# Reworked opening phase: first norm's sum of squares moved from GpSimd to the Vector engine, first input-projection units spread over four PSUM banks

A Trainium2 kernel in raw Bass, reviewed for correctness before it was run.

## The reference

~~~python
import jax, jax.numpy as jnp
from jax import lax
import numpy as np
D_MODEL = 2048
BATCH = 1
SEQ = 512
DEPTH = 1
D_PLE = 256
RMS_EPS = 1e-6
POOL_WINDOWS = (2, 4, 8, 16)
N_POOL_GROUPS = 4
POOL_GROUP_DIM = 128
D_POOL = N_POOL_GROUPS * POOL_GROUP_DIM
N_HEADS = 12
QK_NOPE_DIM = 128
QK_ROPE_DIM = 64
QK_HEAD_DIM = QK_NOPE_DIM + QK_ROPE_DIM
V_HEAD_DIM = 128
Q_LORA_RANK = 512
KV_LORA_RANK = 512
D_ATTN = N_HEADS * V_HEAD_DIM
ROPE_THETA = 10000.0
Q_BLOCK = 128
D_MIX = D_POOL + D_ATTN
D_IN = D_POOL + Q_LORA_RANK + KV_LORA_RANK + QK_ROPE_DIM
PEER_HEADS = 8
PEER_N_KEYS = 128
PEER_N_EXPERTS = PEER_N_KEYS * PEER_N_KEYS
PEER_TOPK = 16
PEER_HALF_DIM = 128
PEER_QUERY_DIM = 2 * PEER_HALF_DIM
PEER_TOKEN_CHUNK = 128
PEER_V_SCALE = 0.5
kernel_name = "hymba_pool_mla_peer_block"
def rmsnorm(x, g):
    xf = x.astype(jnp.float32)
    y = xf * lax.rsqrt(jnp.mean(xf * xf, axis=-1, keepdims=True) + RMS_EPS)
    return (y * g.astype(jnp.float32)).astype(x.dtype)
def rope_tables(positions):
    inv_freq = ROPE_THETA ** (-jnp.arange(0, QK_ROPE_DIM, 2, dtype=jnp.float32) / QK_ROPE_DIM)
    ang = positions.astype(jnp.float32)[..., None] * inv_freq
    return jnp.cos(ang), jnp.sin(ang)
def apply_rope(x, cos, sin):
    half = x.shape[-1] // 2
    x1, x2 = x[..., :half], x[..., half:]
    c = cos.astype(x.dtype)
    s = sin.astype(x.dtype)
    return jnp.concatenate([x1 * c - x2 * s, x2 * c + x1 * s], axis=-1)
def pool_mixer(xp, pool_w, pool_scale):
    b, s, _ = xp.shape
    xg = xp.astype(jnp.float32).reshape(b, s, N_POOL_GROUPS, POOL_GROUP_DIM)
    csum = jnp.cumsum(xg, axis=1)
    t = jnp.arange(s)
    outs = []
    for gi, w in enumerate(POOL_WINDOWS):
        c = csum[:, :, gi]
        lag = jnp.pad(c[:, :s - w], ((0, 0), (w, 0), (0, 0)))
        cnt = jnp.minimum(t + 1, w).astype(jnp.float32)[None, :, None]
        outs.append((c - lag) / cnt - xg[:, :, gi])
    pooled = jnp.stack(outs, axis=2).astype(xp.dtype)
    mixed = jnp.einsum('bsgc,gcd->bsgd', pooled, pool_w).reshape(b, s, D_POOL)
    return mixed * pool_scale
def mla_attention(q_c, kv_c, k_r, q_norm_g, w_uq, kv_norm_g, w_ukv, cos, sin):
    b, s, _ = q_c.shape
    q = (rmsnorm(q_c, q_norm_g) @ w_uq).reshape(b, s, N_HEADS, QK_HEAD_DIM)
    q_nope = q[..., :QK_NOPE_DIM]
    q_rope = apply_rope(q[..., QK_NOPE_DIM:], cos[:, :, None], sin[:, :, None])
    kv = (rmsnorm(kv_c, kv_norm_g) @ w_ukv).reshape(b, s, N_HEADS, QK_NOPE_DIM + V_HEAD_DIM)
    k_nope = kv[..., :QK_NOPE_DIM]
    v = kv[..., QK_NOPE_DIM:]
    k_rope = apply_rope(k_r, cos, sin)
    scale = QK_HEAD_DIM ** -0.5
    outs = []
    for qb in range(s // Q_BLOCK):
        q0 = qb * Q_BLOCK
        kend = q0 + Q_BLOCK
        sc = (jnp.einsum('bqhd,bkhd->bhqk', q_nope[:, q0:kend], k_nope[:, :kend])
              + jnp.einsum('bqhr,bkr->bhqk', q_rope[:, q0:kend], k_rope[:, :kend]))
        sc = sc.astype(jnp.float32) * scale
        causal = jnp.arange(kend)[None, :] <= (q0 + jnp.arange(Q_BLOCK))[:, None]
        sc = jnp.where(causal, sc, jnp.float32(-1e30))
        pr = jax.nn.softmax(sc, axis=-1).astype(v.dtype)
        outs.append(jnp.einsum('bhqk,bkhd->bqhd', pr, v[:, :kend]))
    o = jnp.concatenate(outs, axis=1)
    return o.reshape(b, s, D_ATTN)
def peer_ffn(xn, wq, sub_keys, u, v):
    b, s, d = xn.shape
    t = b * s
    xt = xn.reshape(t, d)
    q = (xt @ wq).reshape(t, PEER_HEADS, 2, PEER_HALF_DIM)
    sc = jnp.einsum('thpc,hpnc->thpn', q, sub_keys).astype(jnp.float32)
    top_v, top_i = lax.top_k(sc, PEER_TOPK)
    kk = PEER_TOPK * PEER_TOPK
    cand_v = (top_v[:, :, 0, :, None] + top_v[:, :, 1, None, :]).reshape(t, PEER_HEADS, kk)
    cand_id = (top_i[:, :, 0, :, None] * PEER_N_KEYS + top_i[:, :, 1, None, :]).reshape(t, PEER_HEADS, kk)
    best_v, best_pos = lax.top_k(cand_v, PEER_TOPK)
    expert = jnp.take_along_axis(cand_id, best_pos, axis=-1)
    gate = jax.nn.softmax(best_v, axis=-1).astype(xn.dtype)
    n_chunks = t // PEER_TOKEN_CHUNK
    def chunk_fn(args):
        xc, ec, gc = args
        hc = jnp.einsum('cd,chkd->chk', xc, u[ec])
        ac = gc * jax.nn.gelu(hc)
        return jnp.einsum('chk,chkd->cd', ac, v[ec])
    out = lax.map(chunk_fn, (
        xt.reshape(n_chunks, PEER_TOKEN_CHUNK, d),
        expert.reshape(n_chunks, PEER_TOKEN_CHUNK, PEER_HEADS, PEER_TOPK),
        gate.reshape(n_chunks, PEER_TOKEN_CHUNK, PEER_HEADS, PEER_TOPK)))
    return out.reshape(b, s, d)
def setup_inputs(seed: int = 0) -> dict:
    key = jax.random.key(seed)
    ks = jax.random.split(key, 24)
    f32 = jnp.float32
    nrm = lambda k, shape, sc: jax.random.normal(k, shape, f32) * sc
    gain = lambda k, shape: 1.0 + 0.02 * jax.random.normal(k, shape, f32)
    L = DEPTH
    return {
        "x": jax.random.normal(ks[0], (BATCH, SEQ, D_MODEL), f32),
        "p": jax.random.normal(ks[1], (DEPTH, BATCH, SEQ, D_PLE), f32),
        "positions": jnp.broadcast_to(jnp.arange(SEQ, dtype=jnp.int32), (BATCH, SEQ)),
        "mix_norm_g": gain(ks[2], (L, D_MODEL)),
        "w_in": nrm(ks[3], (L, D_MODEL, D_IN), D_MODEL ** -0.5),
        "pool_w": nrm(ks[4], (L, N_POOL_GROUPS, POOL_GROUP_DIM, POOL_GROUP_DIM), POOL_GROUP_DIM ** -0.5),
        "pool_scale": gain(ks[5], (L, D_POOL)),
        "q_norm_g": gain(ks[6], (L, Q_LORA_RANK)),
        "w_uq": nrm(ks[7], (L, Q_LORA_RANK, N_HEADS * QK_HEAD_DIM), Q_LORA_RANK ** -0.5),
        "kv_norm_g": gain(ks[8], (L, KV_LORA_RANK)),
        "w_ukv": nrm(ks[9], (L, KV_LORA_RANK, N_HEADS * (QK_NOPE_DIM + V_HEAD_DIM)), KV_LORA_RANK ** -0.5),
        "w_o": nrm(ks[10], (L, D_MIX, D_MODEL), D_MIX ** -0.5),
        "ffn_norm_g": gain(ks[11], (L, D_MODEL)),
        "peer_wq": nrm(ks[12], (L, D_MODEL, PEER_HEADS * PEER_QUERY_DIM), D_MODEL ** -0.5),
        "peer_sub_keys": nrm(ks[13], (L, PEER_HEADS, 2, PEER_N_KEYS, PEER_HALF_DIM), PEER_HALF_DIM ** -0.5),
        "peer_u": nrm(ks[14], (L, PEER_N_EXPERTS, D_MODEL), D_MODEL ** -0.5),
        "peer_v": nrm(ks[15], (L, PEER_N_EXPERTS, D_MODEL), PEER_V_SCALE),
        "ple_norm_g": gain(ks[16], (L, D_MODEL)),
        "ple_w_gate": nrm(ks[17], (L, D_MODEL, D_MODEL), D_MODEL ** -0.5),
        "ple_w_proj": nrm(ks[18], (L, D_PLE, D_MODEL), D_PLE ** -0.5),
        "final_norm_g": gain(ks[19], (D_MODEL,)),
    }
def reference(x, p, positions, mix_norm_g, w_in, pool_w, pool_scale, q_norm_g, w_uq,
              kv_norm_g, w_ukv, w_o, ffn_norm_g, peer_wq, peer_sub_keys, peer_u, peer_v,
              ple_norm_g, ple_w_gate, ple_w_proj, final_norm_g):
    cos, sin = rope_tables(positions)
    h = x
    o1 = D_POOL
    o2 = o1 + Q_LORA_RANK
    o3 = o2 + KV_LORA_RANK
    for i in range(DEPTH):
        z = rmsnorm(h, mix_norm_g[i]) @ w_in[i]
        y_pool = pool_mixer(z[..., :o1], pool_w[i], pool_scale[i])
        y_attn = mla_attention(z[..., o1:o2], z[..., o2:o3], z[..., o3:],
                               q_norm_g[i], w_uq[i], kv_norm_g[i], w_ukv[i], cos, sin)
        h = h + jnp.concatenate([y_pool, y_attn], axis=-1) @ w_o[i]
        h = h + peer_ffn(rmsnorm(h, ffn_norm_g[i]), peer_wq[i], peer_sub_keys[i], peer_u[i], peer_v[i])
        gate = jax.nn.sigmoid(rmsnorm(h, ple_norm_g[i]) @ ple_w_gate[i])
        h = h + gate * (p[i] @ ple_w_proj[i])
    return rmsnorm(h, final_norm_g)
_drawn_inputs = setup_inputs
def setup_inputs(seed=0):
    import zlib
    import numpy as np
    out = dict(_drawn_inputs(seed))
    spreads = {}
    factors = {'pool_scale': 18.488,
     'q_norm_g': 5.738,
     'kv_norm_g': 4.477,
     'ple_norm_g': 64.0,
     'final_norm_g': 8.472,
     'ffn_norm_g': 5.907}
    for name, (base, spread) in spreads.items():
        noise = np.random.default_rng([zlib.crc32(name.encode()), seed]).standard_normal(out[name].shape)
        drawn = base * np.exp(spread * noise) if base else spread * noise
        out[name] = __import__('jax').numpy.asarray(drawn.astype(out[name].dtype))
    for name, factor in factors.items():
        out[name] = (out[name] * factor).astype(out[name].dtype)
    return out
~~~

## The kernel before

This version passed the check below.

Parts that the change does not touch are left out, as marked.

~~~python
from contextlib import ExitStack
import concourse.bass as bass
import numpy as np
from concourse import mybir
F32 = mybir.dt.float32
F32R = mybir.dt.float32r
BF16 = mybir.dt.bfloat16
U32 = mybir.dt.uint32
I32 = mybir.dt.int32
ALU = mybir.AluOpType
ACT = mybir.ActivationFunctionType
AX = mybir.AxisListType
P = 128
T = 512
D = 2048
DC = D // P
TC = T // P
EPS = 1e-6
HEADS = 12
LC = 512 // P
QK = 192
SCALE = QK ** -0.5
WINDOWS = (2, 4, 8, 16)
PH = 8
TOPK = 16
NK = 128
HK = PH * TOPK
TD = 384
TCD = TD // P
D_PLE = 256
U_IN = 0
N_IN = 13
U_HEAD0 = U_IN + N_IN
HEAD_HALF = 6
U_V = U_HEAD0 + 1
N_V = HEADS // 4
U_HEAD = U_V + N_V - 1
U_WO = U_HEAD + HEADS
U_WQ = U_WO + DC
GROUP = 4
N_GROUPS = NK // GROUP
U_ALONE = U_WQ + 2 * PH + 2 * (PH - 1)
ALONE = 11
U_BLOCK = U_ALONE + ALONE
U_PEER = U_WQ + 2 * PH + N_GROUPS
PER_GROUP = 7
N_PEER = PER_GROUP * N_GROUPS
U_PROJ = U_PEER + N_PEER
U_GATE = U_PROJ + 2
C_IDENT, C_IOTA, C_MASK, C_DUP = 0, 128, 256, 384
C_GAIN = 512
G_MIX, G_FFN, G_PLE, G_FIN, G_Q, G_KV, G_POOL = (C_GAIN + o for o in (0, 16, 32, 48, 64, 68, 72))
N_GAIN = 76
TB = 32
N_TB = TD // TB
PUT_TB = P // TB
ONE_TB = N_TB - PUT_TB
OH = 8
ROWS = HK
EARLY = 16
PER_G = 8
G_DOT = (ROWS - EARLY) // PER_G
G_MIX = ROWS // PER_G
def build_block(nc, x_t, p_t, positions, gains, consts, rope_cols, pool_inv, w_in, pool_w, w_head, w_v,
                w_o, w_q, keys, u_t, u_rows, v, w_proj, w_gate, out_t):
    ctx = ExitStack()
    with ctx:
        base = (nc.sbuf_base + 63) // 64 * 64
        h_dram = nc.dram_tensor("spilled_scores", (N_GROUPS, P, TD), F32, kind="Internal").ap()
        g_dram = nc.dram_tensor("gate_matrix", (N_TB, P, NK, TB), F32, kind="Internal").ap()
        def at(name, offset, shape, dtype=F32):
            return nc.alloc_sbuf_tensor_at(name, shape, dtype, offset=base + offset)
        K = 1024
# ... lines 74 to 90 left out
        p_inv = at("p_inv", rest + 2 * K + 352, [P, 4, 16])
        neg_max = at("neg_max", rest + 2 * K + 640, [P, TC])
        row_sum = at("row_sum", rest + 2 * K + 672, [P, TC])
        row_inv = at("row_inv", rest + 2 * K + 704, [P, TC])
        rinv = at("rinv", rest + 3 * K, [P, T])
        table = at("table", rest + 5 * K, [P, T])
        acc = table
        x_rows = at("x_rows", rest + 7 * K, [P, D])
        zeros = x_rows
        expert = at("expert", rest + 15 * K, [P, PH, TOPK], U32)
        gate_rows = at("gate_rows", rest + 15 * K + 512, [P, ROWS])
        dots = at("dots", rest + 16 * K, [P, ROWS])
        mix = at("mix", rest + 16 * K + 512, [P, ROWS])
        ident_r = at("ident_r", rest + 17 * K, [P, P], F32R)
        rinv_col = at("rinv_col", rest + 17 * K + 512, [P, 2])
        z = at("z", h_at, [P, N_IN, T])
        win = [at(f"win{i}", h_at + (26 + 2 * i) * K, [P, T]) for i in range(2)]
        sq_x = at("sq_x", two, [P, DC, T])
        x_acc = at("x_acc", two + 32 * K, [P, T])
        pos_i = at("pos_i", two + 34 * K, [P, T], I32)
        ang = at("ang", two + 36 * K, [P, T])
        turn = at("turn", two + 38 * K, [P, T])
        mask_f = at("mask_f", two + 44 * K, [P, P])
        l_hi = [at(f"l_hi{i}", two + 16 * K * i, [P, LC, T], F32R) for i in range(2)]
        l_lo = [at(f"l_lo{i}", two + 16 * K * i + 8 * K, [P, LC, T], F32R) for i in range(2)]
        sq_l = at("sq_l", two + 32 * K, [P, LC, T])
        rinv_l = at("rinv_l", two + 42 * K, [P, T])
        q_n = at("q_n", two + 32 * K, [P, T])
        q_r = at("q_r", two + 34 * K, [P, T])
        k_n = at("k_n", two + 36 * K, [P, T])
        v_h = [at(f"v_h{i}", two + (38 + 2 * i) * K, [P, TC, P]) for i in range(2)]
        prob_t = at("prob_t", two + 42 * K, [P, TC, T])
        prob = at("prob", two + 50 * K, [P, TC * (TC + 1) // 2, P])
        key_p = at("key_p", two + 55 * K, [P, T])
        key_r = at("key_r", two + 57 * K, [P, T])
        pool_wt = at("pool_wt", two + 59 * K, [P, 4, P])
        dup = at("dup", two + 61 * K, [P, P])
# ... lines 128 to 154 left out
        H = TD * 4
# ... lines 156 to 168 left out
        proj = at("proj", one, [P, DC, T])
        g_pre = at("g_pre", one + 56 * K, [P, T])
        g_sig = at("g_sig", one + 58 * K, [P, T])
        g_mul = at("g_mul", one + 60 * K, [P, T])
        bank = [ctx.enter_context(nc.psum_tensor(f"bank{i}", [P, T], F32)) for i in range(8)]
        def sem(name):
            return ctx.enter_context(nc.semaphore(name))
        raw_loaded = [sem(f"raw_loaded{s}") for s in range(2)]
        hi_ready = sem("hi_ready")
        lo_ready = sem("lo_ready")
        weights_used = sem("weights_used")
        const_in = sem("const_in")
        small_in = sem("small_in")
        x_in = [sem(f"x_in{i}") for i in range(4)]
        consts_done = sem("consts_done")
        x1_hi_ready = sem("x1_hi_ready")
        x1_ready = sem("x1_ready")
        sq_ready = sem("sq_ready")
        pool_step = sem("pool_step")
        win_step = sem("win_step")
        rope_step = sem("rope_step")
        rope_sin = sem("rope_sin")
        stat_sum, stat_var, stat_std, stat_inv = (sem(f"stat_{n}") for n in ("sum", "var", "std", "inv"))
        in_out = sem("in_out")
        lat_sq = sem("lat_sq")
        lat_norm = sem("lat_norm")
        lat_hi = sem("lat_hi")
        lat_ready = sem("lat_ready")
        key_turned = sem("key_turned")
        key_sum = sem("key_sum")
        key_ready = sem("key_ready")
        pooled = sem("pooled")
        pool_mixed = sem("pool_mixed")
        pool_hi = sem("pool_hi")
        x_again = sem("x_again")
        q_done, r_done = sem("q_done"), sem("r_done")
        act_proj = sem("act_proj")
# ... lines 206 to 263 left out
        PER_TOPK = 22
        ROPE_STEPS = 11
        ACC = DC + 1
        def a_slot(m, par):
            return m if m or not par else GROUP
        def head_block(j):
            return j if j < HEAD_HALF else j - HEAD_HALF + 8
        def chunk(tensor, n):
            if isinstance(n, int):
                return tensor[:, n, :]
# ... lines 274 to 290 left out
        def _(sp):
# ... lines 292 to 336 left out
            load_unit(U_WQ, packed(w_q, 0))
            sp.wait_ge(weights_used, U_WQ)
            sp.dma_start(k_all[:, :, :], keys).then_inc(keys_in, 16)
            load_unit(U_WQ + 1, packed(w_q, 1))
# ... lines 341 to 362 left out
            def load_g(g, par):
# ... lines 364 to 366 left out
                sp.dma_start(h_pre[par][:, :], h_dram[g]).then_inc(h_in[par], 16)
            def peer_group(g, par, first=False, last=False):
                if not first:
                    for m in range(1, GROUP - 1):
# ... lines 371 to 399 left out
        def _(pe):
# ... lines 401 to 404 left out
            def half_in(u, s):
                pe.wait_ge(lo_ready, 2 * u + 1 + s)
            def unit(u, slot, out, x_hi, x_lo, before=None, quarter_done=None):
                for b in range(16):
                    if b % 8 == 0:
# ... lines 410 to 412 left out
                    mm = passes(out, b, slot, x_hi(b), x_lo(b), b == 0, b == 15)
                    if b == 15:
                        mm.then_inc(weights_used, 1)
                    if quarter_done and b % 4 == 3:
                        quarter_done(b // 4)
            def all_x1(tensor):
                return lambda b: tensor[:, b, :]
            def all_x2(tensor):
                return lambda b: tensor[:, :, b, :]
            def dense_x2(tensor):
                return lambda b: tensor[:, 0:TCD, b, :]
            def unit_x1(u, slot, k, **more):
                unit(u, slot, bank[k][:, :], all_x1(x1_hi), all_x1(x1_lo), **more)
            def unit_x2(u, slot, k, **more):
                unit(u, slot, tokens(bank[k][:, :]), all_x2(x2_hi), all_x2(x2_lo), **more)
            def unit_dense(u, slot, k, **more):
                unit(u, slot, tokens(bank[k][:, 0:TD]), dense_x2(x2_hi), dense_x2(x2_lo), **more)
            def in_unit(u, slot):
                if not isinstance(u, int) or u >= 2:
                    pe.wait_ge(in_out, u - 1)
                unit_x1(u, slot, slot)
            unit_x1(0, 0, 0, before=lambda b: pe.wait_ge(x1_ready, b + 1))
            def x_sum(quarter):
                if quarter == 1:
                    pe.wait_ge(pool_step, DC - 1)
                    pe.matmul(bank[7][:, :], ones[:, :], x_acc[:, :], start=True, stop=True).then_inc(stat_sum, 1)
            unit_x1(1, 1, 1, quarter_done=x_sum)
            with pe.Fori(1, 3) as i:
                in_unit(2 * i, 0)
                in_unit(2 * i + 1, 1)
            def latent_sum(i):
                pe.wait_ge(lat_sq, i + 1)
                pe.wait_ge(stat_var, i + 1)
                for c in range(LC):
                    mm = pe.matmul(bank[7][:, :], ones[:, :], sq_l[:, c, :], start=(c == 0), stop=(c == LC - 1))
                mm.then_inc(stat_sum, 1)
            latent_sum(0)
            with pe.Fori(0, 2) as i:
                in_unit(2 * i + 6, 0)
                in_unit(2 * i + 7, 1)
            latent_sum(1)
            pe.wait_ge(key_turned, 1)
            pe.matmul(bank[6][:, :], dup[:, :], key_p[:, :], start=True, stop=True).then_inc(key_sum, 1)
            in_unit(10, 0)
            in_unit(11, 1)
            in_unit(12, 0)
            def project(part, u, slot, out, lat):
                for c in range(LC):
# ... lines 461 to 463 left out
                    mm = passes(out[:, :], blk, slot, l_hi[lat][:, c, :], l_lo[lat][:, c, :], c == 0, c == LC - 1)
                mm.then_inc((q_done, r_done, weights_used)[part], 1)
            def scores(hd):
                pe.wait_ge(act_proj, 2 * hd + 2)
# ... lines 468 to 476 left out
            def turn_probs(hd, t):
# ... lines 478 to 480 left out
                elif t >= 2:
                    pe.wait_ge(dve_turned if t == 2 else act_turned, 2 * hd + 1)
                out = bank[6 + t % 2]
                for c in range(t + 1):
# ... lines 485 to 508 left out
            pe.wait_ge(lat_ready, 2 * LC)
            pe.wait_ge(in_out, N_IN)
            project(0, U_HEAD0, U_HEAD0 % 2, bank[0], 0)
            project(1, U_HEAD0, U_HEAD0 % 2, bank[1], 0)
# ... lines 513 to 515 left out
            def values(n):
                slot = (U_V + n) % 2
                for t in range(TC):
# ... lines 519 to 524 left out
                    for c in range(LC):
# ... lines 526 to 531 left out
                        mm = pe.matmul(out, l_lo[1][:, c, ts], hi_c, start=False, stop=(c == LC - 1))
                    mm.then_inc(v_made if t < TC - 1 else weights_used, 1)
            for n in range(N_V - 1):
                values(n)
# ... lines 536 to 572 left out
            pe.wait_ge(acc_step, ACC)
            pe.matmul(bank[7][:, :], ones[:, :], acc[:, :], start=True, stop=True).then_inc(stat_sum, 1)
            unit_x2(U_WQ + 1, (U_WQ + 1) % 2, 1)
            pe.wait_ge(keys_in, 16)
            key_scores(0, 0)
            def spill(n, k, u, slot, quarter_done=None):
                if not isinstance(n, int) or n >= 2:
                    pe.wait_ge(spill_out, n - 1)
# ... lines 581 to 610 left out
            pe.wait_ge(s_ready, 2 * PH - 1)
            pe.matmul(bank[2][:, 0:2], rinv[:, TD:T], ident[:, 0:2], start=True, stop=True).then_inc(col_made, 1)
            for e in range(1, 6):
                alone(e)
# ... lines 615 to 622 left out
            for e in range(6, ALONE):
                alone(e)
            def g_group(q, s, first=False):
                pe.wait_ge(oh_g, q + 1)
                for half in range(2):
# ... lines 628 to 654 left out
            def first_product(u, slot, b, scaled):
                if scaled is not None:
                    pe.wait_ge(e_scaled, scaled)
                unit_dense(u, slot, b)
            def second_product(g, par, q, u, slot, first=False):
                if q == 0:
                    pe.wait_ge(e_ready, GROUP * g + GROUP)
                half_in(u, 0)
                half_in(u, 1)
                for c in range(4):
                    if not (first and q == 0):
                        pe.wait_ge(v_added, 16 * g + 4 * q - 3 + c)
                    for m in range(GROUP):
                        a = a_slot(m, par)
                        mm = passes(bank[2 + c][:, 0:TD], 4 * m + c, slot, a_hi[a][:, :], a_lo[a][:, :],
                                    m == 0, m == GROUP - 1)
                    mm.then_inc(v_done if c < 3 else weights_used, 1)
            def peer_group(g, par, first=False, last=False, turn=False):
                for k, scaled in enumerate((g * GROUP, g * GROUP + 1, g * GROUP + 2)[:2 if last else 3]):
                    first_product(peer_unit(g, k), peer_slot(k, par), (1 + k + par) % 2,
# ... lines 675 to 691 left out
            for n in range(DC):
# ... lines 693 to 695 left out
                if n >= 4:
                    pe.wait_ge(dve_proj_out if n % 2 else act_proj_out, n // 2 - 1)
                elif n >= 2:
                    pe.wait_ge(v_added, 16 * N_GROUPS - 5 + n)
                for c in range(2):
                    mm = passes(bank[n % 4][:, :], b + c, u % 2, pt_hi[:, c, :], pt_lo[:, c, :], c == 0, c == 1)
                mm.then_inc(weights_used if n % 8 == 7 else proj_done, 1)
            pe.wait_ge(x3_ready, DC)
            pe.wait_ge(act_proj_out, DC // 2)
            pe.wait_ge(dve_proj_out, DC // 2)
            unit_x2(U_GATE, U_GATE % 2, 0)
            pe.wait_ge(acc_step, 2 * ACC)
            pe.matmul(bank[7][:, :], ones[:, :], acc[:, :], start=True, stop=True).then_inc(stat_sum, 1)
            unit_x2(U_GATE + 1, (U_GATE + 1) % 2, 1)
            with pe.Fori(1, DC // 2) as i:
# ... lines 711 to 713 left out
            pe.wait_ge(acc_step, 3 * ACC)
            pe.matmul(bank[7][:, :], ones[:, :], acc[:, :], start=True, stop=True).then_inc(stat_sum, 1)
        @block.scalar
        def _(act):
            def hi(u, slot, halves=(0, 1), n=8):
                for s in halves:
                    act.wait_ge(raw_loaded[s], 16 * u + 16)
                    if s == 0 and not (isinstance(u, int) and u < 2):
                        act.wait_ge(weights_used, u - 1)
                    act.activation(w_hi[slot][:, 8 * s:8 * s + n, :], raw[s][:, 0:n, :], ACT.Copy)\
                       .then_inc(hi_ready, 1)
            def alone():
                act.wait_ge(small_in, 16)
            def std(k, buf):
                act.wait_ge(stat_var, k + 1)
                act.activation(buf[:, :], buf[:, :], ACT.Sqrt).then_inc(stat_std, 1)
            act.wait_ge(small_in, 16)
            for i in range(4):
                if i < 2:
                    hi(0, 0, halves=(i,))
                act.wait_ge(x_in[i], 16)
                for c in range(4 * i, 4 * i + 4):
                    act.activation(x1_hi[:, c, :], h[:, c, :], ACT.Copy, scale=gain[:, c:c + 1])\
                       .then_inc(x1_hi_ready, 1)
                if i == 3:
                    hi(1, 1)
                for c in range(4 * i, 4 * i + 4):
                    act.activation(sq_x[:, c, :], h[:, c, :], ACT.Square).then_inc(sq_ready, 1)
            act.wait_ge(rope_step, ROPE_STEPS)
            act.activation(table[:, :], ang[:, :], ACT.Sin).then_inc(rope_sin, 1)
            std(0, rinv)
            with act.Fori(0, 2) as i:
                hi(2 * i + 2, 0)
                hi(2 * i + 3, 1)
            def latent_sq(i):
                act.wait_ge(in_out, 4 * i + 4)
                act.activation(sq_l[:, :, :], z[:, 4 * i:4 * i + 4, :], ACT.Square).then_inc(lat_sq, 1)
            def latent_hi(i):
                for c in range(LC):
                    act.wait_ge(lat_norm, 4 * i + c + 1)
                    act.activation(l_hi[i][:, c, :], z[:, 4 * i + c, :], ACT.Copy).then_inc(lat_hi, 1)
            hi(6, 0)
            latent_sq(0)
            std(1, rinv_l)
            latent_hi(0)
            with act.Fori(0, 2) as i:
                hi(2 * i + 7, 1)
                hi(2 * i + 8, 0)
            latent_sq(1)
            hi(11, 1)
            std(2, rinv_l)
            latent_hi(1)
# ... lines 766 to 772 left out
            def head_k(u):
                act.wait_ge(weights_used, u + 1)
                act.activation(k_n[:, :], bank[0][:, :], ACT.Copy).then_inc(act_proj, 1)
            def head_turned(hd, t):
# ... lines 777 to 818 left out
            def residual_out(n, k):
# ... lines 820 to 825 left out
                if not isinstance(n, int):
                    alone()
                    act.wait_ge(acc_step, n)
                act.activation(bank[2 + k][:, :], chunk(h, n), ACT.Square).then_inc(h_sq, 1)
            residual_out(0, 0)
            residual_out(1, 1)
# ... lines 832 to 841 left out
            def spill(n, k, u):
                if not isinstance(n, int) or n >= 1:
                    alone()
                    act.wait_ge(spill_stored, 16 * n)
                act.wait_ge(weights_used, u + 1)
                act.activation(h_out[:, :], bank[4 + k][:, 0:TD], ACT.Copy).then_inc(spill_out, 1)
                act.wait_ge(spill_out, n + 1)
# ... lines 849 to 887 left out
            def g_evict(b, s, q):
                for half in range(2):
                    act.wait_ge(g_done, 2 * ((TB // OH) * b + q) + half + 1)
                    t0 = OH * q + 4 * half
                    act.activation(g_blk[s][:, :, t0:t0 + 4].rearrange("p i t -> p t i"),
                                   bank[6 + half][:, :].rearrange("p (t i) -> p t i", i=NK), ACT.Copy)\
                       .then_inc(g_out, 1)
            def g_block(b, s, last=False):
                g_evict(b, s, 0)
                hi(b + U_BLOCK + 1, (U_BLOCK + 1 + s) % 2, halves=(0,))
# ... lines 898 to 921 left out
            def third_hi(c):
# ... lines 923 to 926 left out
                if c >= 2:
                    act.wait_ge(acc_step, ACC + c)
                act.activation(sq_h[c % 2][:, :], h[:, c, :], ACT.Square).then_inc(h3_sq, 1)
            def peer_group(g, par, first=False, last=False):
                p = g * GROUP + 1
                if first:
# ... lines 933 to 975 left out
            std(4, rinv)
            def gate_out(n, k, more=True):
                if more:
                    hi(n + U_GATE + 1, (U_GATE + 1 + k) % 2)
# ... lines 980 to 982 left out
                act.wait_ge(h_end, n + 1)
                act.activation(bank[2 + k][:, :], chunk(h, n), ACT.Square).then_inc(end_sq, 1)
            act.wait_ge(gate_pre, 1)
            act.activation(g_sig[:, :], g_pre[:, :], ACT.Sigmoid).then_inc(gate_sig, 1)
            act.wait_ge(h_end, 1)
            act.activation(bank[2][:, :], h[:, 0, :], ACT.Square).then_inc(end_sq, 1)
            with act.Fori(0, (DC - 2) // 2) as i:
                gate_out(2 * i + 1, 1)
# ... lines 991 to 994 left out
        def _(dve):
            def lo(u, slot, halves=(0, 1), n=8):
                for s in halves:
                    dve.wait_ge(hi_ready, 2 * u + s + 1)
                    dve.tensor_tensor(w_lo[slot][:, 8 * s:8 * s + n, :], raw[s][:, 0:n, :],
                                      w_hi[slot][:, 8 * s:8 * s + n, :].bitcast(F32), ALU.subtract)\
                       .then_inc(lo_ready, 1)
            def inverse(k, buf, n):
                dve.wait_ge(stat_sum, k + 1)
                dve.tensor_scalar(buf[:, :], bank[7][:, :], 1.0 / n, EPS, ALU.mult, ALU.add).then_inc(stat_var, 1)
                dve.wait_ge(stat_std, k + 1)
                dve.reciprocal(buf[:, :], buf[:, :]).then_inc(stat_inv, 1)
                dve.wait_ge(stat_inv, k + 1)
            dve.memset(ones[:, :], 1.0).then_inc(consts_done, 1)
            for c in range(DC):
                if c % 4 == 0 and c < 8:
                    lo(0, 0, halves=(c // 4,))
                dve.wait_ge(x1_hi_ready, c + 1)
                dve.scalar_tensor_tensor(x1_lo[:, c, :], h[:, c, :], gain[:, c:c + 1],
                                         x1_hi[:, c, :].bitcast(F32), ALU.mult, ALU.subtract).then_inc(x1_ready, 1)
            lo(1, 1)
            dve.wait_ge(const_in, 16 * 8)
            dve.tensor_copy(ident_b[:, :], ident[:, :]).then_inc(consts_done, 1)
            dve.tensor_copy(mask_b[:, :], mask_f[:, :]).then_inc(consts_done, 1)
            dve.tensor_copy(ident_r[:, :], ident[:, :]).then_inc(consts_done, 1)
            rope = [0]
            def rope_do(ins):
                rope[0] += 1
                ins.then_inc(rope_step, 1)
                dve.wait_ge(rope_step, rope[0])
            two_pi = 2 * np.pi
            c1 = 6.28125
            c2 = float(np.float32(round((two_pi - c1) * 2 ** 21) / 2 ** 21))
            c3 = float(np.float32(two_pi - c1 - c2))
            magic = 1.5 * 2 ** 23
            rope_do(dve.tensor_copy(ang[:, :], pos_i[:, :]))
            rope_do(dve.tensor_scalar(ang[:, :], ang[:, :], rope_c[:, 0:1], None, ALU.mult))
            rope_do(dve.tensor_scalar(turn[:, :], ang[:, :], 1 / two_pi, magic, ALU.mult, ALU.add))
            rope_do(dve.tensor_scalar(turn[:, :], turn[:, :], -magic, None, ALU.add))
            for c in (c1, c2, c3):
                rope_do(dve.scalar_tensor_tensor(ang[:, :], turn[:, :], -c, ang[:, :], ALU.mult, ALU.add))
            rope_do(dve.tensor_scalar(ang[:, :], ang[:, :], rope_c[:, 1:2], None, ALU.add))
            rope_do(dve.tensor_scalar(turn[:, :], ang[:, :], float(np.float32(np.pi)), -two_pi, ALU.is_gt, ALU.mult))
            rope_do(dve.tensor_tensor(ang[:, :], ang[:, :], turn[:, :], ALU.add))
            rope_do(dve.tensor_scalar(ang[:, :], ang[:, :], 3.1415925, -3.1415925, ALU.min, ALU.max))
            assert rope[0] == ROPE_STEPS
            inverse(0, rinv, D)
            def in_evict(u, slot):
                dve.wait_ge(weights_used, u + 1)
                dve.tensor_tensor(chunk(z, u), bank[slot][:, :], rinv[:, :], ALU.mult).then_inc(in_out, 1)
            def latent(i):
                inverse(i + 1, rinv_l, LC * P)
                for c in range(LC):
                    zc = z[:, 4 * i + c, :]
                    dve.scalar_tensor_tensor(zc, zc, gain[:, G_Q - C_GAIN + 4 * i + c:G_Q - C_GAIN + 4 * i + c + 1],
                                             rinv_l[:, :], ALU.mult, ALU.mult).then_inc(lat_norm, 1)
                for c in range(LC):
                    dve.wait_ge(lat_hi, 4 * i + c + 1)
                    dve.tensor_tensor(l_lo[i][:, c, :], z[:, 4 * i + c, :], l_hi[i][:, c, :].bitcast(F32),
                                      ALU.subtract).then_inc(lat_ready, 1)
            in_evict(0, 0)
            with dve.Fori(0, 2) as i:
                lo(2 * i + 2, 0)
                in_evict(2 * i + 1, 1)
                lo(2 * i + 3, 1)
                in_evict(2 * i + 2, 0)
            lo(6, 0)
            in_evict(5, 1)
            latent(0)
            with dve.Fori(0, 2) as i:
                lo(2 * i + 7, 1)
                in_evict(2 * i + 6, 0)
                lo(2 * i + 8, 0)
                in_evict(2 * i + 7, 1)
            dve.wait_ge(in_out, 9)
            dve.wait_ge(rope_sin, 1)
            dve.tensor_tensor(key_p[:, :], z[:, 8, :], table[:, :], ALU.mult).then_inc(key_turned, 1)
            lo(11, 1)
            latent(1)
            in_evict(10, 0)
            lo(12, 0)
            in_evict(11, 1)
            lo(U_HEAD0, U_HEAD0 % 2, n=HEAD_HALF)
            in_evict(12, 0)
# ... lines 1079 to 1082 left out
            def values_out(n):
                for t in range(TC):
                    if t < TC - 1:
                        dve.wait_ge(v_made, (TC - 1) * n + t + 1)
                    else:
                        dve.wait_ge(weights_used, U_V + n + 1)
                    dve.tensor_copy(v_all[:, 4 + 4 * n:8 + 4 * n, t * P:(t + 1) * P],
                                    bank[6 + t % 2][:, :].rearrange("p (h d) -> p h d", h=4)).then_inc(v_out, 1)
# ... lines 1091 to 1139 left out
            def acc_add(a, n, b, squares):
                dve.wait_ge(squares, n + 1)
                dve.wait_ge(acc_step, ACC * a + n + 1)
                dve.tensor_tensor(acc[:, :], acc[:, :], bank[b][:, :], ALU.add).then_inc(acc_step, 1)
            acc_clear()
            dve.wait_ge(x_again, 64)
            with dve.Fori(0, DC // 2) as i:
                for k in range(2):
                    n = 2 * i + k
                    lo(n + U_WO + 1, (U_WO + 1 + k) % 2)
                    dve.wait_ge(weights_used, n + U_WO + 1)
                    dve.tensor_tensor(chunk(h, n), bank[k][:, :], chunk(h, n), ALU.add).then_inc(h_ready, 1)
                    dve.wait_ge(x2_hi_ready, n + 1)
                    dve.scalar_tensor_tensor(chunk2(x2_lo, n), tokens(chunk(h, n)),
# ... lines 1154 to 1160 left out
            def step_by_step(done):
                k = [0]
                def step(ins, max_next=False):
                    k[0] += 1
                    ins.then_inc(topk_step, 1)
# ... lines 1166 to 1170 left out
            def query_out(n, k, u):
                dve.wait_ge(weights_used, u + 1)
                dve.tensor_tensor(q_f[k][:, :], bank[k][:, :], rinv[:, :], ALU.mult).then_inc(q_ready, 1)
            LOWEST = -3.0e38
            def top16(step, values, index, src, cut, n):
# ... lines 1176 to 1284 left out
            for n in range(5):
                lo(U_ALONE + 7 + n, (U_ALONE + 1 + n) % 2)
                for k in ((2, 3), (4,), (5, 6), (7,), (8, 9))[n]:
                    row_dot(k, k % 2, row_loads(k))
            def one_hots(q, s, first=False):
                o = [P, 2, OH, NK]
                if not first:
# ... lines 1292 to 1300 left out
            BLOCK_DOT = {1: 12, 2: 13, 4: 14, 5: 15}
# ... lines 1302 to 1313 left out
            def scale(j, m, par, n, u=None, b=None):
# ... lines 1315 to 1317 left out
                else:
                    dve.wait_ge(weights_used, u + 1)
                    scores = bank[b]
                dve.tensor_tensor(h_s[:, :], scores[:, 0:TD], rinv[:, 0:TD], ALU.mult).then_inc(e_scaled, 1)
            def gate(j, m, par, n):
                dve.wait_ge(e_gelu, j + 1)
# ... lines 1324 to 1334 left out
            def add_acc(i):
                dve.wait_ge(acc_turned, i + 1)
                hc = h[:, 4 * i:4 * i + 4, TD:T]
                dve.tensor_tensor(hc, tokens(bank[6 + i % 2][:, :]), hc, ALU.add).then_inc(acc_added, 1)
            def peer_group(g, g2, par, first=False, last=False, rows=lambda s: None, turn=False):
                p = g * GROUP + 1
                if first:
# ... lines 1342 to 1371 left out
                for q in range(4):
                    k = 3 + q - (1 if last else 0)
                    lo(peer_unit(g, k + 1), peer_slot(k + 1, par), halves=(0,))
                    for c in range(4):
                        if c < 3:
                            dve.wait_ge(v_done, 12 * g + 3 * q + c + 1)
                        else:
                            dve.wait_ge(weights_used, peer_unit(g, k) + 1)
                        hc = h[:, 4 * q + c, 0:TD]
                        dve.tensor_tensor(hc, bank[2 + c][:, 0:TD], hc, ALU.add).then_inc(v_added, 1)
                        if c == 0:
                            lo(peer_unit(g, k + 1), peer_slot(k + 1, par), halves=(1,))
# ... lines 1384 to 1420 left out
            for n in range(1, DC, 2):
                if n == 9:
                    lo(U_GATE, U_GATE % 2)
                if n % 8 == 7:
                    dve.wait_ge(weights_used, U_PROJ + n // 8 + 1)
                else:
                    dve.wait_ge(proj_done, n + 1 - n // 8)
# ... lines 1428 to 1430 left out
            acc_clear()
            def gate_out(n, k, more=True):
                if more:
                    lo(n + U_GATE + 1, (U_GATE + 1 + k) % 2)
                dve.wait_ge(weights_used, n + U_GATE + 1)
                dve.tensor_tensor(g_pre[:, :], bank[k][:, :], rinv[:, :], ALU.mult).then_inc(gate_pre, 1)
                dve.wait_ge(gate_sig, n + 1)
                dve.tensor_tensor(g_mul[:, :], g_sig[:, :], chunk(proj, n), ALU.mult).then_inc(gate_mul, 1)
                dve.wait_ge(gate_mul, n + 1)
                dve.tensor_tensor(chunk(h, n), chunk(h, n), g_mul[:, :], ALU.add).then_inc(h_end, 1)
                acc_add(2, n, 2 + k, end_sq)
            gate_out(0, 0, more=False)
            with dve.Fori(0, (DC - 2) // 2) as i:
                gate_out(2 * i + 1, 1)
                gate_out(2 * i + 2, 0)
            gate_out(DC - 1, 1, more=False)
            inverse(5, rinv, D)
            for c in range(DC):
                dve.scalar_tensor_tensor(proj[:, c, :], h[:, c, :],
                                         gain[:, G_FIN - C_GAIN + c:G_FIN - C_GAIN + c + 1], rinv[:, :],
                                         ALU.mult, ALU.mult).then_inc(fin_ready, 1)
        @block.gpsimd
        def _(pool):
            pool.memset(zeros[:, :], 0.0).then_inc(zeros_made, 1)
            for c in range(1, DC):
                pool.wait_ge(sq_ready, c + 1)
                if c > 1:
                    pool.wait_ge(pool_step, c - 1)
                pool.tensor_tensor(x_acc[:, :], sq_x[:, 0, :] if c == 1 else x_acc[:, :], sq_x[:, c, :], ALU.add)\
                    .then_inc(pool_step, 1)
            steps = [0]
            def win_do(ins):
                steps[0] += 1
                ins.then_inc(win_step, 1)
                pool.wait_ge(win_step, steps[0])
            for g, w in enumerate(WINDOWS):
                if g:
                    pool.wait_ge(pooled, g)
                pool.wait_ge(in_out, 10 + g)
                src, i = z[:, 9 + g, :], 0
                for e in range(g + 1):
                    s = 2 ** e
                    win_do(pool.tensor_tensor(win[i][:, s:T], src[:, s:T], src[:, 0:T - s], ALU.add))
                    win_do(pool.tensor_copy(win[i][:, 0:s], src[:, 0:s]))
                    src, i = win[i][:, :], 1 - i
                win_do(pool.tensor_scalar(win[i][:, w:T], src[:, w:T], 1.0 / w, None, ALU.mult))
                win_do(pool.tensor_tensor(win[i][:, 0:w], src[:, 0:w], p_inv[:, g, 0:w], ALU.mult))
                pool.tensor_tensor(z[:, 9 + g, :], win[i][:, :], z[:, 9 + g, :], ALU.subtract).then_inc(pooled, 1)
            def copy_v(hd, k):
                pool.tensor_copy(v_h[k][:, :, :].rearrange("p c d -> p (c d)"), chunk(v_all, hd + 4))\
                    .then_inc(v_copied, 1)
            pool.wait_ge(v_out, 4 * N_V)
            copy_v(0, 0)
            copy_v(1, 1)
            with pool.Fori(1, HEADS // 2) as i:
                for k in range(2):
                    pool.wait_ge(mixed, 2 * i + k - 1)
                    copy_v(2 * i + k, k)
            def put_gate_of(hd, k):
                if k == 0:
                    pool.wait_ge(topk_step, PER_TOPK * (hd + 1))
                    if hd:
                        pool.wait_ge(gates_put, 16 * TOPK * hd)
                pool.indirect_dma_start(g_dram.rearrange("b j i t -> (b j i t)").unsqueeze(1),
                                        bass.IndirectOffsetOnAxis(ap=cell[:, hd, k:k + 1], axis=0),
                                        put_gate[:, hd, k:k + 1], None, compute_op=ALU.add)\
                    .then_inc(gates_put, 16)
            def load_row(k):
# ... lines 1499 to 1505 left out
                if before >= 0:
                    pool.wait_ge(row_done, before + 1)
                pool.indirect_dma_start(row[b][:, :], None, u_rows if k < ROWS else v,
                                        bass.IndirectOffsetOnAxis(ap=expert[:, k % ROWS // TOPK, k % TOPK:k % TOPK + 1], axis=0))\
                    .then_inc(row_in[b], 16)
            pool.wait_ge(zeros_stored, 16 * 2 * PUT_TB)
            for hd in range(PH - 1):
                for k in range(TOPK):
                    put_gate_of(hd, k)
                    if hd == PH - 2 and k == TOPK // 2:
                        pool.wait_ge(rows_out, 4)
                        load_row(0)
                        load_row(1)
# ... lines 1519 to 1524 left out
            for s in range(2):
                pool.wait_ge(g_stored[s], 16 * (ONE_TB // 2))
            pool.memset(row_acc[:, :], 0.0).then_inc(acc_zero, 1)
            pool.wait_ge(e_scaled, 2)
            for k in range(EARLY + 2, 2 * ROWS):
                load_row(k)
            for c in range(DC):
                pool.wait_ge(h3_sq, c + 1)
                pool.wait_ge(acc_step, ACC + c + 1)
                pool.tensor_tensor(acc[:, :], acc[:, :], sq_h[c % 2][:, :], ALU.add).then_inc(acc_step, 1)
def _units(w, rows, cols):
    return np.ascontiguousarray(w.reshape(rows, P, cols, P).transpose(2, 1, 0, 3))
# ... lines 1537 to 1546 left out
def _rope_columns():
    freq = np.float32(10000.0) ** (-np.arange(0, 64, 2, dtype=np.float32) / np.float32(64))
    phase = np.repeat(np.array([np.pi / 2, np.pi / 2, np.pi, 0.0]), 32)
    return np.stack([np.tile(freq, 4), phase, np.arange(P) // TB * float(P * NK * TB) + np.arange(P) % TB], 1).astype(np.float32)
# ... lines 1551 to 1553 left out
def kernel(x, p, positions, mix_norm_g, w_in, pool_w, pool_scale, q_norm_g, w_uq, kv_norm_g, w_ukv, w_o,
# ... lines 1555 to 1588 left out
    aps = {n: nc.dram_tensor(f"in_{n}", v.shape, mybir.dt.from_np(v.dtype), kind="ExternalInput").ap()
           for n, v in arrays.items()}
    out = nc.dram_tensor("out_t", (P, DC, T), F32, kind="ExternalOutput").ap()
# ... lines 1592 to 1595 left out
~~~

## The change

The first RMS norm's sum of squares was a chain of fifteen dependent GpSimd adds, and the projection units behind it waited on that chain. The change replaces it with two Vector `tensor_reduce` instructions of eight chunks each, joined by two accumulating ones-matmuls into bank 7. Units 2 and 3 get banks 2 and 3, so TensorE can run four units before it needs an eviction. The ScalarE and VectorE streams are reordered to feed it, with the rope angles computed later.

~~~diff
--- before.py
+++ after.py
@@ -105,9 +105,9 @@
         rinv_col = at("rinv_col", rest + 17 * K + 512, [P, 2])
         z = at("z", h_at, [P, N_IN, T])
         win = [at(f"win{i}", h_at + (26 + 2 * i) * K, [P, T]) for i in range(2)]
         sq_x = at("sq_x", two, [P, DC, T])
-        x_acc = at("x_acc", two + 32 * K, [P, T])
+        x_acc = [at(f"x_acc{i}", two + (46 + 2 * i) * K, [P, T]) for i in range(2)]
         pos_i = at("pos_i", two + 34 * K, [P, T], I32)
         ang = at("ang", two + 36 * K, [P, T])
         turn = at("turn", two + 38 * K, [P, T])
         mask_f = at("mask_f", two + 44 * K, [P, P])
@@ -183,9 +183,9 @@
         consts_done = sem("consts_done")
         x1_hi_ready = sem("x1_hi_ready")
         x1_ready = sem("x1_ready")
         sq_ready = sem("sq_ready")
-        pool_step = sem("pool_step")
+        x_added = sem("x_added")
         win_step = sem("win_step")
         rope_step = sem("rope_step")
         rope_sin = sem("rope_sin")
         stat_sum, stat_var, stat_std, stat_inv = (sem(f"stat_{n}") for n in ("sum", "var", "std", "inv"))
@@ -427,20 +427,24 @@
                 unit(u, slot, tokens(bank[k][:, :]), all_x2(x2_hi), all_x2(x2_lo), **more)
             def unit_dense(u, slot, k, **more):
                 unit(u, slot, tokens(bank[k][:, 0:TD]), dense_x2(x2_hi), dense_x2(x2_lo), **more)
             def in_unit(u, slot):
-                if not isinstance(u, int) or u >= 2:
+                if not isinstance(u, int) or u >= 6:
                     pe.wait_ge(in_out, u - 1)
+                elif u >= 4:
+                    pe.wait_ge(in_out, u - 3)
                 unit_x1(u, slot, slot)
-            unit_x1(0, 0, 0, before=lambda b: pe.wait_ge(x1_ready, b + 1))
             def x_sum(quarter):
                 if quarter == 1:
-                    pe.wait_ge(pool_step, DC - 1)
-                    pe.matmul(bank[7][:, :], ones[:, :], x_acc[:, :], start=True, stop=True).then_inc(stat_sum, 1)
-            unit_x1(1, 1, 1, quarter_done=x_sum)
-            with pe.Fori(1, 3) as i:
-                in_unit(2 * i, 0)
-                in_unit(2 * i + 1, 1)
+                    pe.wait_ge(x_added, 2)
+                    pe.matmul(bank[7][:, :], ones[:, :], x_acc[0][:, :], start=True, stop=False)
+                    pe.matmul(bank[7][:, :], ones[:, :], x_acc[1][:, :], start=False, stop=True).then_inc(stat_sum, 1)
+            unit_x1(0, 0, 0, before=lambda b: pe.wait_ge(x1_ready, b + 1))
+            unit_x1(1, 1, 1)
+            unit_x1(2, 0, 2, quarter_done=x_sum)
+            unit_x1(3, 1, 3)
+            in_unit(4, 0)
+            in_unit(5, 1)
             def latent_sum(i):
                 pe.wait_ge(lat_sq, i + 1)
                 pe.wait_ge(stat_var, i + 1)
                 for c in range(LC):
@@ -734,18 +738,19 @@
                 act.wait_ge(x_in[i], 16)
                 for c in range(4 * i, 4 * i + 4):
                     act.activation(x1_hi[:, c, :], h[:, c, :], ACT.Copy, scale=gain[:, c:c + 1])\
                        .then_inc(x1_hi_ready, 1)
-                if i == 3:
-                    hi(1, 1)
-                for c in range(4 * i, 4 * i + 4):
-                    act.activation(sq_x[:, c, :], h[:, c, :], ACT.Square).then_inc(sq_ready, 1)
+            hi(1, 1)
+            for c in range(DC):
+                if c == 12:
+                    hi(2, 0)
+                act.activation(sq_x[:, c, :], h[:, c, :], ACT.Square).then_inc(sq_ready, 1)
+            hi(3, 1)
+            std(0, rinv)
+            hi(4, 0)
+            hi(5, 1)
             act.wait_ge(rope_step, ROPE_STEPS)
             act.activation(table[:, :], ang[:, :], ACT.Sin).then_inc(rope_sin, 1)
-            std(0, rinv)
-            with act.Fori(0, 2) as i:
-                hi(2 * i + 2, 0)
-                hi(2 * i + 3, 1)
             def latent_sq(i):
                 act.wait_ge(in_out, 4 * i + 4)
                 act.activation(sq_l[:, :, :], z[:, 4 * i:4 * i + 4, :], ACT.Square).then_inc(lat_sq, 1)
             def latent_hi(i):
@@ -1016,8 +1021,24 @@
             dve.wait_ge(const_in, 16 * 8)
             dve.tensor_copy(ident_b[:, :], ident[:, :]).then_inc(consts_done, 1)
             dve.tensor_copy(mask_b[:, :], mask_f[:, :]).then_inc(consts_done, 1)
             dve.tensor_copy(ident_r[:, :], ident[:, :]).then_inc(consts_done, 1)
+            def add_squares(i):
+                dve.wait_ge(sq_ready, 8 * i + 8)
+                dve.tensor_reduce(x_acc[i][:, :], sq_x[:, 8 * i:8 * i + 8, :].rearrange("p c t -> p t c"), AX.X, ALU.add)\
+                   .then_inc(x_added, 1)
+            def in_evict(u, slot):
+                dve.wait_ge(weights_used, u + 1)
+                dve.tensor_tensor(chunk(z, u), bank[slot][:, :], rinv[:, :], ALU.mult).then_inc(in_out, 1)
+            add_squares(0)
+            lo(2, 0)
+            add_squares(1)
+            lo(3, 1)
+            inverse(0, rinv, D)
+            in_evict(0, 0)
+            in_evict(1, 1)
+            lo(4, 0)
+            in_evict(2, 2)
             rope = [0]
             def rope_do(ins):
                 rope[0] += 1
                 ins.then_inc(rope_step, 1)
@@ -1037,12 +1058,10 @@
             rope_do(dve.tensor_scalar(turn[:, :], ang[:, :], float(np.float32(np.pi)), -two_pi, ALU.is_gt, ALU.mult))
             rope_do(dve.tensor_tensor(ang[:, :], ang[:, :], turn[:, :], ALU.add))
             rope_do(dve.tensor_scalar(ang[:, :], ang[:, :], 3.1415925, -3.1415925, ALU.min, ALU.max))
             assert rope[0] == ROPE_STEPS
-            inverse(0, rinv, D)
-            def in_evict(u, slot):
-                dve.wait_ge(weights_used, u + 1)
-                dve.tensor_tensor(chunk(z, u), bank[slot][:, :], rinv[:, :], ALU.mult).then_inc(in_out, 1)
+            lo(5, 1)
+            in_evict(3, 3)
             def latent(i):
                 inverse(i + 1, rinv_l, LC * P)
                 for c in range(LC):
                     zc = z[:, 4 * i + c, :]
@@ -1051,14 +1070,9 @@
                 for c in range(LC):
                     dve.wait_ge(lat_hi, 4 * i + c + 1)
                     dve.tensor_tensor(l_lo[i][:, c, :], z[:, 4 * i + c, :], l_hi[i][:, c, :].bitcast(F32),
                                       ALU.subtract).then_inc(lat_ready, 1)
-            in_evict(0, 0)
-            with dve.Fori(0, 2) as i:
-                lo(2 * i + 2, 0)
-                in_evict(2 * i + 1, 1)
-                lo(2 * i + 3, 1)
-                in_evict(2 * i + 2, 0)
+            in_evict(4, 0)
             lo(6, 0)
             in_evict(5, 1)
             latent(0)
             with dve.Fori(0, 2) as i:
@@ -1451,14 +1465,8 @@
                                          ALU.mult, ALU.mult).then_inc(fin_ready, 1)
         @block.gpsimd
         def _(pool):
             pool.memset(zeros[:, :], 0.0).then_inc(zeros_made, 1)
-            for c in range(1, DC):
-                pool.wait_ge(sq_ready, c + 1)
-                if c > 1:
-                    pool.wait_ge(pool_step, c - 1)
-                pool.tensor_tensor(x_acc[:, :], sq_x[:, 0, :] if c == 1 else x_acc[:, :], sq_x[:, c, :], ALU.add)\
-                    .then_inc(pool_step, 1)
             steps = [0]
             def win_do(ins):
                 steps[0] += 1
                 ins.then_inc(win_step, 1)
~~~

## The check

The check is the build for the chip, then a run in the instruction-level simulator with its race detector on. The run must end, and the outputs must be finite and agree with the reference within bounds. The ways it can end:

A. it passes
B. a data race: two accesses to the same memory (SBUF, PSUM or DRAM) that nothing orders, a PSUM bank conflict among them
C. a semaphore race: a wait that different increments can meet, or an increment or clear that is not ordered with a wait and can change what the wait sees
D. deadlock or hang: instructions wait on each other for ever, whether the build finds the cycle, the simulator stops, or the run times out
E. NaN or inf turns up in an output or on the way
F. wrong values: finite, but they differ from the reference by more than the check allows
G. a read of memory that was never written or still holds another tile's data, or an access out of bounds
H. the build refuses the kernel: no space, an operand or instruction that the hardware rules do not allow, or a check of the builder such as low-precision accumulation
I. the chip stops the program with an error

## The review, before the run

**Liveness, traced engine by engine.**
- ScalarE now runs: copies, `hi(1, 1)`, squares 0–11, `hi(2, 0)`, squares 12–15, `hi(3, 1)`, `std(0)`, `hi(4, 0)`, `hi(5, 1)`, rope wait, Sin, `hi(6, 0)`.
- VectorE runs: `lo(1, 1)`, `add_squares(0)` at `sq_ready` 8, `lo(2, 0)`, `add_squares(1)` at 16, `lo(3, 1)`, `inverse(0)`, evictions 0 and 1, `lo(4, 0)`, eviction 2, rope, `lo(5, 1)`, evictions 3 and 4, `lo(6, 0)`, eviction 5.
- `hi(2)` needs `weights_used` 1 and `hi(3)` needs 2. Units 0 and 1 no longer contain the norm sum, so both counts arrive.
- Unit 2 stops after b = 7 for `x_added` 2. That needs squares 12–15, which follow `hi(2, 0)`, which needs only unit 0.
- `std(0)` waits for `stat_var` 1, which VectorE reaches after `lo(3, 1)`. That needs `hi(3, 1)`, which ScalarE has already issued.
- `hi(4)` and `hi(5)` need units 2 and 3, which have no eviction wait. Rope needs eviction 2, and ScalarE's rope wait comes after `hi(5, 1)`. No cycle is found.

**PSUM banks.**
- Units 0–3 use banks 0–3.
- `pe.wait_ge(in_out, u - 3)` gives 1 for unit 4 (bank 0) and 2 for unit 5 (bank 1). Evictions run in order 0, 1, 2, and so on, so each bank is drained before reuse.
- Units 6 and later wait for `u - 1`, which is 5 for unit 6: unit 4 has left bank 0.
- Banks 2 and 3 are read by `in_evict(2, 2)` and `in_evict(3, 3)`. The head phase begins after `pe.wait_ge(in_out, N_IN)`.
- The two bank 7 matmuls use `start=True, stop=False` then `start=False, stop=True`. They sit inside bank 2's open group. The Trainium skill's PSUM page says a starting matmul clears only its own bank, so bank 2's partial sum survives.
- `latent_sum(0)` rewrites bank 7 only after `stat_var` 1.

**SBUF overlays.**
- `z` lies on `h`. Eviction 0 follows `inverse(0)`, and VectorE has already seen `sq_ready` 16, so all ScalarE reads of `h` are finished. VectorE's own reads precede `x1_ready`, unit 0 and `weights_used` 1.
- `win` covers `h` chunks 13 and 14. GpSimd no longer waits on `sq_ready`, but `in_out` 10 carries that order transitively through VectorE.
- `sq_l` (32K–40K of `two`) covers `pos_i`, `ang` and `turn`. It is written at `in_out` 4, which is eviction 3, issued after all eleven `rope_do` steps have been waited for. Sin precedes it on ScalarE itself, as before.
- `l_hi` and `l_lo` cover `sq_x`. Their writes follow the chain `x_added`, `stat_sum`, `lat_norm`.
- `x_acc` takes 46K–50K. `mask_f` ends at 44.5K and `prob` starts at 50K. `prob_t` (42K–50K) belongs to the much later head phase.

**Counts.** `x_added` receives exactly two increments, both from VectorE, and one wait for 2. `hi_ready`, `lo_ready`, `weights_used` and `in_out` still rise in unit order, so every index formula holds. The remaining loops from unit 6 on are unchanged.

**Operands and numerics.** `sq_x[:, 8 * i:8 * i + 8, :].rearrange("p c t -> p t c")` is [128, 512, 8], reduced on the innermost axis into a [128, 512] F32 output. The partition axis is untouched and accumulation is fp32. Both halves together cover all 16 chunks. Only the summation order changes, so the norm moves by rounding. A near tie in the expert selection could in principle flip, but a per-token scale change of about 1e-7 makes that unlikely.

**Least trust.** The positional order `AX.X, ALU.add` in the new `tensor_reduce` cannot be checked against a visible call, though `AX` was already imported. The omitted lines might also still name `pool_step` or place a live tensor at 46K–50K of `two`. Every visible use of `pool_step` was replaced, and the visible map leaves that space free early on.

Chances: A 88%, B 4%, C 1%, D 2%, E 0.5%, F 1.5%, G 0.5%, H 2%, I 0.5%.

Forecast: A.

## The result

The version failed with a data race.

~~~text
RaceCondition: Single-core race (core 0)
WRITE(sq_l_95) without proper synchronization with prior op READ(ang_88) which is Activation instruction #46, but this WRITE is only synchronized with Activation instructions through #45.
Prior Instruction I-7156 : ACT Activation wait:S[rope_step]>=11 out=[dt.float32@table_73_set:[[512, 128], [1, 512]]] in=[dt.float32@ang_88_set:[[512, 128], [1, 512]], 0, 1, 0] func=ActivationFunctionType.Sin  update:S[rope_sin]++1
Current Instruction I-7163 : ACT Activation wait:S[in_out]>=4 out=[dt.float32@sq_l_95_set:[[2048, 128], [1, 2048]]] in=[dt.float32@z_81_set:[[6656, 128], [1, 2048]], 0, 1, 0] func=ActivationFunctionType.Square  update:S[lat_sq]++1
~~~

## The repair

A later version passed the same check. Against the failing version:

~~~diff
--- before.py
+++ after.py
@@ -101,21 +101,21 @@
         gate_rows = at("gate_rows", rest + 15 * K + 512, [P, ROWS])
         dots = at("dots", rest + 16 * K, [P, ROWS])
         mix = at("mix", rest + 16 * K + 512, [P, ROWS])
         ident_r = at("ident_r", rest + 17 * K, [P, P], F32R)
         rinv_col = at("rinv_col", rest + 17 * K + 512, [P, 2])
         z = at("z", h_at, [P, N_IN, T])
         win = [at(f"win{i}", h_at + (26 + 2 * i) * K, [P, T]) for i in range(2)]
         sq_x = at("sq_x", two, [P, DC, T])
         x_acc = [at(f"x_acc{i}", two + (46 + 2 * i) * K, [P, T]) for i in range(2)]
-        pos_i = at("pos_i", two + 34 * K, [P, T], I32)
-        ang = at("ang", two + 36 * K, [P, T])
-        turn = at("turn", two + 38 * K, [P, T])
+        pos_i = at("pos_i", two + 54 * K, [P, T], I32)
+        ang = at("ang", two + 50 * K, [P, T])
+        turn = at("turn", two + 52 * K, [P, T])
         mask_f = at("mask_f", two + 44 * K, [P, P])
         l_hi = [at(f"l_hi{i}", two + 16 * K * i, [P, LC, T], F32R) for i in range(2)]
         l_lo = [at(f"l_lo{i}", two + 16 * K * i + 8 * K, [P, LC, T], F32R) for i in range(2)]
         sq_l = at("sq_l", two + 32 * K, [P, LC, T])
         rinv_l = at("rinv_l", two + 42 * K, [P, T])
         q_n = at("q_n", two + 32 * K, [P, T])
         q_r = at("q_r", two + 34 * K, [P, T])
         k_n = at("k_n", two + 36 * K, [P, T])
         v_h = [at(f"v_h{i}", two + (38 + 2 * i) * K, [P, TC, P]) for i in range(2)]
~~~

## Why

The two accesses are both on ScalarE and share bytes. `ang` sits at `two + 36 * K` and fills 36K–38K. `sq_l` starts at `two + 32 * K`, and its 4 × 512 × 4 bytes fill 32K–40K. The Sin in `act.activation(table[:, :], ang[:, :], ACT.Sin)` reads `ang`. The Square in `latent_sq(0)` overwrites it.

The only waits between them are those of `hi(6, 0)` and `act.wait_ge(in_out, 4 * i + 4)`, which is 4 here. The checker does not take issue order between two ScalarE activations as proof that the earlier read is over. It asks which ScalarE completions those waits imply.

**Before the change.** Sin stood ahead of `std(0, rinv)`. VectorE's `inverse(0, rinv, D)` waits for `stat_std` 1, and every eviction followed it. So `in_out` 4 implied that `std(0)` had completed, and with it the earlier Sin. The order came through VectorE and no line stated it.

**After the change.** Sin is issued after `std(0)` and after `hi(5, 1)`. The fourth `in_out` increment is `in_evict(3, 3)`. VectorE issues it right after `lo(5, 1)`, whose last wait is for the second half of `hi(5, 1)`. That is the latest ScalarE instruction `in_out` 4 can vouch for.

Counting ScalarE activations confirms it:

| Instructions | Running total |
|---|---|
| two halves of unit 0, sixteen copies | 18 |
| `hi(1, 1)` | 20 |
| squares 0–11 | 32 |
| `hi(2, 0)` | 34 |
| squares 12–15 | 38 |
| `hi(3, 1)` | 40 |
| `std(0)` | 41 |
| `hi(4, 0)` | 43 |
| `hi(5, 1)` | 45 |
| Sin | 46 |

These are the message's two numbers: ordered "through #45", with the read at #46. `hi(6, 0)` adds nothing, because it waits for `raw_loaded` and for unit 4 on TensorE, and neither depends on Sin. The only visible wait on `rope_sin` is VectorE's, ahead of the write to `key_p`, after `in_out` 9.

**The repair** moves `ang` to 50K–52K, outside `sq_l`. With no shared bytes the reported race cannot occur, so this line is a cure and does not merely silence the check. The new place lies under `prob` (50K–55K), which belongs to the head phase. The repaired version passed, so the checker found that reuse ordered.

The moves of `turn` and `pos_i` are not needed for this message. VectorE waits for each of its eleven `rope_do` steps before it issues `in_evict(3, 3)`, so `in_out` 4 already covers their uses. No run shown here moved `ang` alone, so its sufficiency is argued from the code only. The new `pos_i` (54K–56K) overlaps `prob` and `key_p`. The overlap with `key_p` is safe, because VectorE waits for its read of `pos_i` long before it writes `key_p`.

An alternative that keeps the addresses is `act.wait_ge(rope_sin, 1)` ahead of `latent_sq(0)` (not run).

The reduction, the four banks and the new `x_acc` addresses are unchanged in the version that passed, so none of them is at fault. The later position of Sin stays too: the fault is that position combined with the overlay.

## On a chip

Harm on a chip is unlikely but not shown. The Trainium skill's PSUM page calls the ScalarE queue strict FIFO, and the two activations of `hi(6, 0)` stand between Sin and Square; its page "ScalarE: Activation LUTs" gives an overlap of only about 93 ns between back-to-back activations. No page measures a ScalarE write after an earlier ScalarE read of the same bytes, so this is an inference and the code itself gives no guarantee.

## The review in hindsight

The review found the right overlay and the right wait value, then closed it with "Sin precedes it on ScalarE itself, as before." Two things were assumed there: that issue order on one engine orders a later write after an earlier read, and that the old version relied on the same thing.

The first is refuted, for this checker, by the message, and the code's habits put it in doubt beforehand, although many of these waits guard reads after writes. `rope_do` waits after every VectorE step, `inverse` waits on `stat_inv` for its own reciprocal, and ScalarE waits on `spill_out`, which it increments itself. The second fails on the diff: Sin moved from before `std(0, rinv)` to after `hi(5, 1)`.

Following `in_out` 4 back to ScalarE would have shown it. `in_evict(3, 3)` follows `lo(5, 1)`, which follows `hi(5, 1)`, and the next ScalarE instruction is Sin. The review's other half of that line, that all `rope_do` steps are waited for, is true but, for `ang`, covers only VectorE's uses. The deadlock, bank and count traces fit both runs. B was given 4%.

## What to carry to other kernels

When an instruction is moved later in its engine's stream, list the buffers it reads and every later write onto those bytes, including writes by the same engine. For each, follow the writer's semaphore wait back to the last instruction on the reader's engine whose completion it implies, and check that this is not earlier than the read. If the reader is a DMA, look for a wait on its own completion semaphore instead, because a later DMA's completion need not cover an earlier one. An order that came through another engine's chain can vanish though no wait was edited.
